# A change to a kernel

A Trainium2 kernel in raw Bass for eight cores. Each change is traced through the code before it is run; then its result is given, and at the end why.

## The inputs

From the reference program:

~~~python
D_MODEL = 1024
BATCH = 4
SEQ = 4096
DEPTH = 1
N_MEM = 256
CONV_WIDTH = D_MODEL
CONV_K = 3
POOL_WINDOWS = (2, 4, 8, 16)
POOL_GROUPS = len(POOL_WINDOWS)
POOL_WIDTH = D_MODEL
POOL_GROUP_DIM = POOL_WIDTH // POOL_GROUPS
X_HEADS = 4
X_HEAD_DIM = D_MODEL // X_HEADS
X_WIDTH = X_HEADS * X_HEAD_DIM
N_BRANCH = 3
D_FF = ((8 * D_MODEL // 3 + 255) // 256) * 256
EPS = 1e-6
IN_SPLITS = (CONV_WIDTH, CONV_WIDTH, CONV_WIDTH, POOL_WIDTH, X_WIDTH, D_MODEL, D_MODEL, D_MODEL)
D_IN = sum(IN_SPLITS)
kernel_name = "hybrid_gated_conv_pool_memxattn_block"
def setup_inputs(seed: int = 0) -> dict:
    key = jax.random.key(seed)
    ks = jax.random.split(key, 20)
    f32 = jnp.float32
    L = DEPTH
    def nrm(k, shape, fan_in):
        return jax.random.normal(k, shape, f32) * (fan_in ** -0.5)
    def gain(k, shape):
        return 1.0 + 0.05 * jax.random.normal(k, shape, f32)
    return {
        "x": jax.random.normal(ks[0], (BATCH, SEQ, D_MODEL), f32),
        "mem": jax.random.normal(ks[1], (BATCH, N_MEM, D_MODEL), f32),
        "norm_mix": gain(ks[2], (L, D_MODEL)),
        "w_in": nrm(ks[3], (L, D_MODEL, D_IN), D_MODEL),
        "conv_w": nrm(ks[4], (L, CONV_K, CONV_WIDTH), CONV_K),
        "w_conv_out": nrm(ks[5], (L, CONV_WIDTH, D_MODEL), CONV_WIDTH),
        "w_pool": nrm(ks[6], (L, POOL_GROUPS, POOL_GROUP_DIM, POOL_GROUP_DIM), POOL_GROUP_DIM),
        "pool_scale": gain(ks[7], (L, POOL_WIDTH)),
        "norm_mem": gain(ks[8], (L, D_MODEL)),
        "w_kv": nrm(ks[9], (L, D_MODEL, 2 * X_WIDTH), D_MODEL),
        "w_xattn_out": nrm(ks[10], (L, X_WIDTH, D_MODEL), X_WIDTH),
        "w_out": nrm(ks[11], (L, D_MODEL, D_MODEL), D_MODEL),
        "norm_ffn": gain(ks[12], (L, D_MODEL)),
        "w_gate": nrm(ks[13], (L, D_MODEL, D_FF), D_MODEL),
        "w_up": nrm(ks[14], (L, D_MODEL, D_FF), D_MODEL),
        "w_down": nrm(ks[15], (L, D_FF, D_MODEL), D_FF),
        "norm_final": gain(ks[16], (D_MODEL,)),
    }
~~~

## The kernel

This version passes the check below. Parts that the changes do not touch are left out, as marked.

~~~python
import numpy as np
import concourse.bass as bass
import concourse.mybir as mybir
from concourse.bass_utils import run_bass_kernel_spmd
F32 = mybir.dt.float32
BF16 = mybir.dt.bfloat16
AF = mybir.ActivationFunctionType
ALU = mybir.AluOpType
AX = mybir.AxisListType
P = 128
D = 1024
KC = 8
# ... lines 13 to 18 left out
NT = TM // P
# ... lines 20 to 27 left out
B_A, C_A, U_A, G_A, G_P, G_X = 0, 1, 2, 5, 6, 7
# ... lines 29 to 32 left out
XS = ("S1", "S2", "S3")
class Steps:
# ... lines 35 to 37 left out
    def handle(self, sem):
        if sem not in self.handles:
            self.handles[sem] = self.nc.alloc_semaphore(sem)
# ... lines 41 to 49 left out
    def at(self, *step):
        sem, value = self.known["over"][step] if self.known else ("counting", 1)
        return self.handle(sem), value
# ... lines 53 to 55 left out
    def wait_ge(self, sem, value):
        if self.passed.get(sem.name, 0) < value:
            self.passed[sem.name] = value
            self.engine.wait_ge(sem, value)
# ... lines 60 to 75 left out
def ring_places():
    place, before, holder = {}, {}, {}
# ... lines 78 to 87 left out
    def conv(hf, g):
        new(*[("in", hf, o, g) for o in (C_A, U_A, B_A)])
# ... lines 90 to 141 left out
def emit(nc, known):
    steps = Steps(nc, known)
    done, dma, at = steps.done, steps.dma, steps.at
# ... lines 145 to 208 left out
    def part(product, n):
# ... lines 210 to 252 left out
    h_sums = {"S1": atoms(40, 2), "S2": atoms(42, 2), "S3": wx[1], "S4": wx[0]}
    pair_sets = {"C": ((1, C_A), (1, U_A)), "X": ((1, G_X), None), "A": ((1, G_A), (1, G_P))}
    def pair_slots(q, g):
        return tuple(("PC", 1, g) if p is None else ("in",) + p + (g,) for p in pair_sets[q])
    def pair_sum(q, j, n):
        k = ("T1", "T2", "T3", "T4").index(n)
        if q == "C":
# ... lines 260 to 263 left out
    def pair_kept(q):
        return T[4][:, 0:TM] if q == "C" else xb(3)
    def pair_odd_tile(q, j):
        if q == "C":
# ... lines 268 to 282 left out
    def tensor(engine):
# ... lines 284 to 309 left out
        def first_c(j, k):
            off, n = FIRST[k]
            o = PS[:, (3 * j + k) * 512:(3 * j + k) * 512 + n]
            room(("C", 0, j, k), 1, 3 * j + k)
            pe.wait_ge(*at("loaded", ("in", 0, C_A, 0)))
            for i in ((0, 1, 2, 3), (4, 5, 6), (7, 8))[k]:
                pe.wait_ge(*at("h", 0, i))
            matmuls([(o, lw(("in", 0, C_A, 0), kc, j * P), h_view(0, kc, off - HALO, n), kc == 0, kc == KC - 1)
                     for kc in range(KC)]).then_inc(
                *done("conv_ps", ("C", 0, j, k), *([("used", ("in", 0, C_A, 0))] if (j, k) == (1, 2) else [])))
# ... lines 320 to 325 left out
        def project(kind, hf, j, slot, sem, history=False):
            pe.wait_ge(*at("loaded", slot))
            for i in range(NT):
                pe.wait_ge(*at("h", hf, i + 1 if hf == 0 else i))
            over_tokens((kind, hf, j), slot, j % 2, lambda kc, a, n: h_view(hf, kc, a, n), history).then_inc(
                *done(sem, (kind, hf, j), *([("used", slot)] if j % 2 else [])))
# ... lines 332 to 334 left out
        def kv(v):
            for hlf in range(2):
# ... lines 337 to 339 left out
                for g in range(2):
                    pe.wait_ge(*at("loaded", ("kv", 4 * v + 2 * hlf + g)))
# ... lines 342 to 345 left out
        def a_fold():
            for n in range(8):
# ... lines 348 to 350 left out
                pe.wait_ge(*at("loaded", ("qT", h)))
# ... lines 352 to 355 left out
        def fold(g, which, hlf):
            slot = ("pT", g) if which == 0 else ("xo", g)
            b = room(("fold", g, which, hlf), 2)
            pe.wait_ge(*at("loaded", slot))
# ... lines 360 to 387 left out
        def merge_chunk(hf, j):
            g = j // 2
            project("Ga", hf, j, ("in", hf, G_A, g), "merge_ps")
            pe.wait_ge(*at("loaded", ("co", hf, g)))
            pe.wait_ge(*at("z", hf, 7))
            over_tokens(("co", hf, j), ("co", hf, g), j % 2, lambda kc, a, n: zT[:, kc, a:a + n], False).then_inc(
                *done("merge_ps", ("co", hf, j), *([("used", ("co", hf, g))] if j % 2 else [])))
            project("PC", hf, j, ("PC", hf, g), "merge_ps", hf == 0)
            project("Gp", hf, j, ("in", hf, G_P, g), "merge_ps")
            project("Gx", hf, j, ("in", hf, G_X, g), "merge_ps")
            pe.wait_ge(*at("loaded", ("VO", hf, g)))
            for i in range(NT):
                pe.wait_ge(*at("pt", hf, i))
            over_tokens(("VO", hf, j), ("VO", hf, g), j % 2, lambda kc, a, n: V_PT[hf][:, kc, a:a + n], False).then_inc(
                *done("merge_ps", ("VO", hf, j), *([("used", ("VO", hf, g))] if j % 2 else [])))
        def pair_product(q, name, j, bk, w, x, first, *used):
            ins = None
            for k in range(4):
                ins = engine.matmul(bank(bk), w(k), x(k), start=first and k == 0, stop=k == 3, skip_group_check=True)
            ins.then_inc(*done("pair_ps", (q + name, j), *used))
        def pair_plain(slot, kh, j):
            return lambda k: lw(slot, kh * 4 + k, j % 2 * P)
        def pair_summed(q, j, n):
            return lambda k: pair_sum(q, j, n)[:, k * P:(k + 1) * P]
        def h_plain(tk, kh):
            return lambda k: HB[:, kh * 4 + k, tk * 512:(tk + 1) * 512]
        def h_summed(n):
            return lambda k: h_sums[n][:, k * 512:(k + 1) * 512]
        def pair_begin(q, j):
            even = pair_slots(q, j // 2)[0]
            b = banks.turn(3)
            room((q + " even", j), 1, b)
            pe.wait_ge(*at("loaded", even))
            pe.wait_ge(*at("pair sums", q, j))
            for p in range(2):
                pe.wait_ge(*at("h sums", p))
            pair_product(q, "P1", j, b, pair_plain(even, 0, j), h_plain(0, 0), True)
            room((q + " odd", j), 1, b + 2)
            pair_product(q, "P5", j, b + 2, pair_summed(q, j, "T1"), h_summed("S1"), True)
        def pair_middle(q, j):
            even, odd = pair_slots(q, j // 2)
            b = banks.base[(q + " even", j)]
            banks.put((q + " seeded", j), b + 1, 1)
            pe.wait_ge(*at(q + "P1 copied", j))
            pair_product(q, "P6", j, b + 1, pair_summed(q, j, "T2"), h_summed("S2"), False)
            pair_product(q, "P2", j, b, pair_plain(even, 1, j), h_plain(0, 1), False, *([("used", even)] if j % 2 else []))
            pe.wait_ge(*at(q + "P5 kept", j))
            pair_product(q, "P3", j, b + 2, pair_plain(odd, 1, j), h_summed("S4"), False, *([("used", odd)] if j % 2 else []))
            pe.wait_ge(*at(q + "P1+P6 kept", j))
            pair_product(q, "P7", j, b + 1, pair_summed(q, j, "T3"), h_summed("S3"), False)
        def pair_end(q, j):
            pe.wait_ge(*at(q + " odd 2", j))
            pair_product(q, "P4", j, banks.base[(q + " seeded", j)], pair_summed(q, j, "T4"), h_plain(1, 1), False)
        def merge_pairs(j):
            g = j // 2
            pair_begin("X", j)
            pair_middle("X", j)
            pair_begin("A", j)
            pair_end("X", j)
            pair_middle("A", j)
            pe.wait_ge(*at("loaded", ("co", 1, g)))
            pe.wait_ge(*at("z", 1, 7))
            over_tokens(("co", 1, j), ("co", 1, g), j % 2, lambda kc, a, n: zT[:, kc, a:a + n], False).then_inc(
                *done("merge_ps", ("co", 1, j), *([("used", ("co", 1, g))] if j % 2 else [])))
            pair_end("A", j)
            pe.wait_ge(*at("loaded", ("VO", 1, g)))
            for i in range(NT):
                pe.wait_ge(*at("pt", 1, i))
            over_tokens(("VO", 1, j), ("VO", 1, g), j % 2, lambda kc, a, n: V_PT[1][:, kc, a:a + n], False).then_inc(
                *done("merge_ps", ("VO", 1, j), *([("used", ("VO", 1, g))] if j % 2 else [])))
        def o_tile(hf, i):
            b = room(("o", hf, i), 2, 6 if hf else None)
            for q in range(4):
                pe.wait_ge(*at("loaded", ("wo", hf, q)))
            pe.wait_ge(*at("merged", hf, 7))
            matmuls([(bank(b + nb), V_M[hf][:, kc, i * P:(i + 1) * P],
                      rg(("wo", hf, nb * 2 + kc // 4), (kc % 4) * 512, (kc % 4 + 1) * 512), kc == 0, kc == KC - 1)
# ... lines 465 to 477 left out
        def gate_up(hf, c, between):
# ... lines 479 to 484 left out
            def sums(n):
                return lambda k: ring[:, PLACE[("xs", n)], k * 512:(k + 1) * 512]
            room(("guA", hf, c), 1, bA)
            pe.wait_ge(*at("w sums", hf, c))
            pe.wait_ge(*at("x sums", hf, 3))
            product("P1", hf, c, bA, ws(0), x_plain(0, 0), True)
            room(("guY", hf, c), 1, bY)
            product("P5", hf, c, bY, we(0), sums("S1"), True)
# ... lines 493 to 497 left out
            product("P6", hf, c, bC, ws(1024), sums("S2"), False)
# ... lines 499 to 502 left out
            product("P7", hf, c, bC, we(512), sums("S3"), False)
# ... lines 504 to 555 left out
        for jj in range(2):
            project("U", 0, jj, ("in", 0, U_A, 0), "conv_ps", True)
            project("B", 0, jj, ("in", 0, B_A, 0), "conv_ps")
# ... lines 559 to 562 left out
        def conv(hf, j, a=None, b=None, c=None):
            g = j // 2
            project("C", hf, j, ("in", hf, C_A, g), "conv_ps", hf == 0)
            if a:
                a()
            project("U", hf, j, ("in", hf, U_A, g), "conv_ps", hf == 0)
            if b:
                b()
            project("B", hf, j, ("in", hf, B_A, g), "conv_ps")
            if c:
                c()
        conv(0, 2)
        a_fold()
        conv(0, 3)
        for j in range(4, 8):
            k = 2 * (j - 4)
            def ahead(j=j, k=k):
                if j >= 6:
                    fold(0, j - 6, 0)
                    fold(0, j - 6, 1)
                score(0, k)
            conv(0, j, a=ahead, c=lambda k=k: score(0, k + 1))
            if j == 4:
                kv(1)
        for j in range(8):
            merge_chunk(0, j)
            if j in (0, 2, 4):
                for which in range(2):
                    for hlf in range(2):
                        fold(j // 2 + 1, which, hlf)
        for j in range(8):
            pair_begin("C", j)
            pair_middle("C", j)
            if j < 3:
                o_tile(0, 3 * j)
            elif j >= 4:
                score(1, 2 * (j - 4))
            if j != 3:
                pair_end("C", j)
            if j < 3:
                o_tile(0, 3 * j + 1)
            project("B", 1, j, ("in", 1, B_A, j // 2), "conv_ps")
            if j == 3:
                pair_end("C", j)
            if j < 2:
                o_tile(0, 3 * j + 2)
            elif j >= 4:
                score(1, 2 * (j - 4) + 1)
        for j in range(8):
            merge_pairs(j)
        for hf in range(2):
            for c in range(NF):
                gate_up(hf, c, lambda: o_tile(1, 2 * c - 5) if hf == 0 and 3 <= c <= 6 else None)
                if hf == 0 and 2 <= c <= 5:
                    o_tile(1, 2 * c - 4)
            banks.next = 6
            for i in range(NT):
                down(hf, i)
    def scalar(engine):
        act = Engine(engine)
        def fn(out, in_, func, **kw):
            return engine.activation(out=out, in_=in_, func=func, **kw)
        def root(norm, n=1, rows=P):
            return fn(st(norm, 1, n, rows), st(norm, 0, n, rows), AF.Sqrt, bias=EPS, scale=1.0 / D)
        def a_squares(i):
            src, rows = a_source(i)
            act.wait_ge(*at("x", i))
            if i >= 3:
                act.wait_ge(*at("a root", i - 3))
            fn(T[(2, 3, 5)[i % 3]][:rows, 0:D], src, AF.Square, accum_out=st(("a", i), 0, 1, rows)).then_inc(
                *done("norm_act", ("a squared", i)))
            act.wait_ge(*at("a squared", i))
# ... lines 635 to 649 left out
        for j in range(2):
            act.wait_ge(*at("gain", 1) if j == 0 else at("a root", 8))
            for k, (off, n) in enumerate(FIRST):
                act.wait_ge(*at("C", 0, j, k))
                fn(ca_of(j)[:, off:off + n], part(("C", 0, j, k), n), AF.Copy).then_inc(
                    *done("conv_act", ("C kept", 0, j) if k == 2 else ("C part", j, k), ("emptied", ("C", 0, j, k))))
# ... lines 656 to 662 left out
        def keep_c(hf, j):
            act.wait_ge(*at("C", hf, j))
# ... lines 665 to 668 left out
            fn(like(ca_of(j)[:, lo_of(hf):TH], hf), projected(("C", hf, j), hf), AF.Copy).then_inc(
                *done("conv_act", ("C kept", hf, j), ("emptied", ("C", hf, j))))
        def tap0(hf, j):
            act.wait_ge(*at("CU", hf, j))
            act.wait_ge(*at("small"))
            if j >= 1:
                act.wait_ge(*at("z", hf, j - 1))
            engine.mul(out=T[2][:, 0:TM], in_=T[1][:, HALO - 2:HALO - 2 + TM], mul=cw(j, 0)).then_inc(
                *done("conv_act", ("tap 0", hf, j)))
        def keep_b(j):
            act.wait_ge(*at("B", 0, j))
# ... lines 680 to 683 left out
            fn(T[4][:, 0:TM], of(("B", 0, j)), AF.Copy).then_inc(
                *done("conv_act", ("B kept", j), ("emptied", ("B", 0, j))))
        for j in range(2):
            tap0(0, j)
# ... lines 688 to 698 left out
        def softmax(hf, i):
            ex, c = T[5 + i % 2], (i % 4) * 12
            act.wait_ge(*at("maximum", hf, i))
            if i >= 2:
                act.wait_ge(*at("probabilities", hf, i - 2))
            elif hf == 1:
                act.wait_ge(*(at("CU", 1, 3) if i else at("CP4", 3)))
            else:
                act.wait_ge(*at("a normed", 0))
            for h in range(4):
                ins = fn(ex[:, h * 256:(h + 1) * 256], quarter(("score", hf, i), h), AF.Exp, bias=sm[:, c + h:c + h + 1],
                         scale=1.0, accum_out=sm[:, c + 4 + h:c + 5 + h])
            ins.then_inc(*done("exp_act", ("exp", hf, i), ("emptied", ("score", hf, i))))
# ... lines 712 to 721 left out
        for j in range(2, 8):
            keep_c(0, j)
            if j >= 4:
                if j >= 6:
                    fold0(0, j - 6)
                softmax(0, 2 * (j - 4))
            tap0(0, j)
            keep_b(j)
            if j >= 4:
                softmax(0, 2 * (j - 4) + 1)
# ... lines 732 to 789 left out
            fn(hbt(user)[:, :], src, AF.Square, accum_out=st(name, 0)).then_inc(*done("norm_act", ("squared",) + name))
            act.wait_ge(*at("squared", *name))
            root(name).then_inc(*done("norm_act", ("root",) + name))
        def o_norm(i):
            act.wait_ge(*at("x1", 0, i))
            norm2(("c", 0, i), ("o", i), xb(i))
        def pair_keep(q, j):
            b = banks.base[(q + " even", j)]
            act.wait_ge(*at(q + "P1", j))
            for old in sorted(banks.old[(q + " seeded", j)], key=str):
                act.wait_ge(*at("emptied", old))
            fn(bank(b + 1), bank(b), AF.Copy).then_inc(*done("pair_act", (q + "P1 copied", j)))
            act.wait_ge(*at(q + "P5", j))
            if q == "C":
                act.wait_ge(*(at("C odd 2", j - 1) if j else at("pooled", 0, 7)))
            elif q == "A":
                act.wait_ge(*at("X odd 2", j))
            elif j >= 1:
                act.wait_ge(*at("A odd 2", j - 1))
            else:
                act.wait_ge(*at("x1 stored", 0, NT - 1))
                act.wait_ge(*at("normed", "o", NT - 1))
            fn(pair_kept(q)[:, L], bank(b + 2), AF.Copy).then_inc(*done("pair_act", (q + "P5 kept", j)))
        def pair_keep_2(q, j):
            act.wait_ge(*at(q + "P6", j))
            fn(pair_kept(q)[:, R], bank(banks.base[(q + " seeded", j)]), AF.Copy).then_inc(
                *done("pair_act", (q + "P1+P6 kept", j)))
        def keep_pair_c(j):
            pair_keep("C", j)
            pair_keep_2("C", j)
            act.wait_ge(*at("CP4", j))
            if j >= 2:
                act.wait_ge(*at("CU", 1, j - 2))
            else:
                act.wait_ge(*at("merged", 0, 7))
            fn(ca_of(j)[:, HALO:TH], of(("C even", j)), AF.Copy).then_inc(
                *done("conv_act", ("C kept", 1, j), ("emptied", ("C even", j)), ("emptied", ("C seeded", j))))
        for j in range(4):
            keep_pair_c(j)
            if 3 * j < NT:
                o_norm(3 * j)
            tap0(1, j)
            for i in range(3 * j + 1, min(3 * j + 3, NT)):
                o_norm(i)
        for j in range(4, 8):
            keep_pair_c(j)
            softmax(1, 2 * (j - 4))
            tap0(1, j)
            softmax(1, 2 * (j - 4) + 1)
        def pair_gate(q, j, tile):
            act.wait_ge(*at(q + "P4", j))
            fn(T[tile][:, 0:TM], of((q + " even", j)), AF.Sigmoid).then_inc(
                *done("gate_act", ("G" + q.lower() + " gate", 1, j), ("emptied", (q + " even", j)),
                      ("emptied", (q + " seeded", j))))
        def merge_pairs(j):
            pair_keep("X", j)
            pair_keep_2("X", j)
            if j >= 1:
                act.wait_ge(*at("pooled", 1, j - 1))
            else:
                act.wait_ge(*at("merged", 0, 7))
            act.wait_ge(*at("up stash", j))
            fn(T[4][:, HALO - 16:HALO], ust[:, j, :], AF.Copy).then_inc(*done("gate_act", ("history", j)))
            pair_keep("A", j)
            if j >= 1:
                act.wait_ge(*at("merged", 1, j - 1))
            else:
                act.wait_ge(*at("z", 1, 7))
            pair_gate("X", j, 2)
            pair_keep_2("A", j)
            act.wait_ge(*at("A odd 1", j))
            act.wait_ge(*at("A odd 2", j))
            fn(T[1][:, 0:TM], T[1][:, 0:TM], AF.Sigmoid).then_inc(*done("gate_act", ("Gp gate", 1, j)))
            if j >= 1:
                act.wait_ge(*at("A merged", 1, j - 1))
            else:
                act.wait_ge(*at("CU", 1, 6))
            pair_gate("A", j, 0)
        for j in range(8):
            merge_pairs(j)
        def silu(hf, c):
            out = T[roles(hf, c)[2]]
            act.wait_ge(*at("P2", hf, c))
            act.wait_ge(*at("P4", hf, c))
            if c >= 2:
# ... lines 875 to 917 left out
        def last_tile():
            q, i = TMP_OF[("y", 1, NT - 1)], NT - 1
            c = STAT[("y", 1, i)]
            for k, (c0, n) in enumerate(LASTB):
                act.wait_ge(*at("y part", k))
                fn(T[1][:, c0:c0 + n], T[q][:, c0:c0 + n], AF.Square, accum_out=stat[:, c + k:c + k + 1]).then_inc(
                    *done("norm_act", ("y part squared", k)))
            act.wait_ge(*at("y mean 2"))
            act.wait_ge(*at("y part squared", 2))
# ... lines 927 to 947 left out
    def vector(engine):
# ... lines 949 to 993 left out
            engine.reciprocal(out=st(("mem", mt), 2), in_=st(("mem", mt), 1)).then_inc(*done("norm_dve", ("mem rstd", mt)))
            dve.wait_ge(*at("mem rstd", mt))
            dve.wait_ge(*at("second gain"))
            scaled(hbt(("tpm", mt))[:, :], xb(2 + mt), ("mem", mt), 1).then_inc(*done("norm_dve", ("mem normed", mt)))
        def c_times_u(hf, j):
            lo = lo_of(hf)
            if j >= 1:
                dve.wait_ge(*at("z", hf, j - 1))
            elif hf == 0:
                dve.wait_ge(*at("gain", 1))
            else:
                dve.wait_ge(*at("merged", 0, 7))
            if hf == 1:
                engine.tensor_copy(out=T[1][:, HALO - 2:HALO], in_=pst[:, j, :]).then_inc(*done("conv_dve", ("CU before", j)))
            dve.wait_ge(*at("C kept", hf, j))
            if hf == 0:
                dve.wait_ge(*at("U", 0, j))
                tt(like(T[1][:, lo:TH], 0), thirds(("U", 0, j)), like(ca_of(j)[:, lo:TH], 0), ALU.mult).then_inc(
                    *done("conv_dve", ("CU", 0, j), ("emptied", ("U", 0, j))))
            else:
                dve.wait_ge(*at("C odd 1", j))
                dve.wait_ge(*at("C odd 2", j))
                tt(T[1][:, HALO:TH], pair_odd_tile("C", j), ca_of(j)[:, HALO:TH], ALU.mult).then_inc(
                    *done("conv_dve", ("CU", 1, j)))
            dve.wait_ge(*at("CU", hf, j))
            if hf == 0:
                engine.tensor_copy(out=pst[:, j, :], in_=T[1][:, TH - 2:TH]).then_inc(*done("conv_dve", ("CU stash", j)))
            dve.wait_ge(*at("tap 0", hf, j))
            for k in (1, 2):
                engine.scalar_tensor_tensor(out=T[2][:, 0:TM], in0=T[1][:, HALO - 2 + k:HALO - 2 + k + TM], scalar=cw(j, k),
                                            in1=T[2][:, 0:TM], op0=ALU.mult, op1=ALU.add).then_inc(
                    *done("conv_dve", ("tap", k, hf, j)))
                dve.wait_ge(*at("tap", k, hf, j))
        def times_b(hf, j):
            if hf == 0:
                dve.wait_ge(*at("B kept", j))
                tt(zT[:, j, :], T[4][:, 0:TM], T[2][:, 0:TM], ALU.mult).then_inc(*done("conv_dve", ("z", 0, j)))
            else:
                dve.wait_ge(*at("B", 1, j))
                if j == 0:
                    dve.wait_ge(*at("co", 0, 7))
                tt(zT[:, j, :], of(("B", 1, j)), T[2][:, 0:TM], ALU.mult).then_inc(
                    *done("conv_dve", ("z", 1, j), ("emptied", ("B", 1, j))))
        for j in range(2):
            c_times_u(0, j)
            times_b(0, j)
            if j == 0:
                dve.wait_ge(*at("tpm", 1))
                engine.tensor_copy(out=memT[:, :, P:2 * P],
                                   in_=bank(banks.base[("tpm", 1)]).bitcast(BF16).rearrange("p (k t) -> p k t", k=8)).then_inc(
                    *done("take_dve", ("memT", 1), ("emptied", ("tpm", 1))))
        def maximum(hf, i):
            c = (i % 4) * 12
            dve.wait_ge(*at("score", hf, i))
            if i >= 4:
                dve.wait_ge(*at("exp", hf, i - 4))
            engine.tensor_reduce(out=sm[:, c:c + 4], in_=of(("score", hf, i)).rearrange("p (h m) -> p h m", h=4),
                                 axis=AX.X, op=ALU.max, negate=True).then_inc(*done("soft_dve", ("maximum", hf, i)))
        def probabilities(hf, i):
            c, ex, user = (i % 4) * 12, T[5 + i % 2], ("pt", hf, i)
            dve.wait_ge(*at("exp", hf, i))
            engine.reciprocal(out=sm[:, c + 8:c + 12], in_=sm[:, c + 4:c + 8]).then_inc(*done("soft_dve", ("1/sum", hf, i)))
            dve.wait_ge(*at("1/sum", hf, i))
            dve.wait_ge(*at(*hb_last(user)))
            tt(hbt(user).rearrange("p (h m) -> p h m", h=4), ex[:, 0:D].rearrange("p (h m) -> p h m", h=4),
               sm[:, c + 8:c + 12].unsqueeze(2).broadcast_to((P, 4, 256)), ALU.mult).then_inc(
                *done("soft_dve", ("probabilities", hf, i)))
        def fold1(g, which):
            slot = (("PC", "VO")[which], 0, g)
            dve.wait_ge(*at("fold", g, which, 1))
            if BEFORE[slot]:
                dve.wait_ge(*at("used", BEFORE[slot]))
                if BEFORE[slot][0] in ("PC", "VO"):
                    dve.wait_ge(*at("stored", BEFORE[slot]))
            dve.wait_ge(*at("folded 0", g, which))
            engine.tensor_copy(out=rg(slot, 1024, 2048), in_=of(("fold", g, which, 1))).then_inc(
                *done("take_dve", ("loaded", slot), ("emptied", ("fold", g, which, 1))))
        for j in range(2, 8):
            if j >= 4:
                k = 2 * (j - 4)
                if j >= 6:
                    fold1(0, j - 6)
                if k:
                    probabilities(0, k - 1)
                maximum(0, k)
            c_times_u(0, j)
            times_b(0, j)
            if j >= 4:
                probabilities(0, k)
                maximum(0, k + 1)
            if j == 2:
                for n in range(1, 8, 2):
                    dve.wait_ge(*at("afold", n))
                    engine.tensor_scalar(out=mT[:, 4:8, (n // 2) * 256:(n // 2 + 1) * 256],
                                         in0=of(("afold", n)).rearrange("p (k m) -> p k m", k=4),
                                         scalar1=1.0 / 16.0, scalar2=None, op0=ALU.mult).then_inc(
                        *done("take_dve", ("A", n), ("emptied", ("afold", n))))
        def h_sum(part):
            c = slice(part * 256, part * 256 + 256)
            x11, x12, x21, x22 = [h_block(tk, kh)[:, :, c] for tk in range(2) for kh in range(2)]
            out = {m: h_sums[m].rearrange("p (k t) -> p k t", k=4)[:, :, c] for m in h_sums}
            for i in (2 * part, 2 * part + 1, 2 * part + 4, 2 * part + 5):
                dve.wait_ge(*at("h", 1, i))
            for which in range(2):
                dve.wait_ge(*at("fold", 3, which, 1))
            tt(out["S1"], x21, x22, ALU.add).then_inc(*done("sum_dve", ("h S1", part)))
            tt(out["S3"], x11, x21, ALU.subtract).then_inc(*done("sum_dve", ("h S3", part)))
            dve.wait_ge(*at("h S1", part))
            tt(out["S2"], out["S1"], x11, ALU.subtract).then_inc(*done("sum_dve", ("h S2", part)))
            dve.wait_ge(*at("h S2", part))
            tt(out["S4"], x12, out["S2"], ALU.subtract).then_inc(*done("sum_dve", ("h sums", part)))
        def pair_sums(q, j):
            even, odd = pair_slots(q, j // 2)
            b11, b21, b12, b22 = [pair_block(s, kh, j) for s in (even, odd) for kh in range(2)]
            out = {n: pair_sum(q, j, n).rearrange("p (k n) -> p k n", k=4) for n in ("T1", "T2", "T3", "T4")}
            dve.wait_ge(*at("loaded", even))
            dve.wait_ge(*at("loaded", odd))
            if q == "C" and j == 0:
                dve.wait_ge(*at("A+P", 0, 7))
            elif q == "C" and j == 4:
                dve.wait_ge(*at("x1 stored", 0, NT - 1))
                dve.wait_ge(*at("normed", "o", NT - 1))
            elif j >= 1:
                dve.wait_ge(*at(q + "P4", j - 1))
            else:
                i = NT - 4 if q == "X" else NT - 3
                dve.wait_ge(*at("x1 stored", 0, i))
                dve.wait_ge(*at("normed", "o", i))
            tt(out["T1"], b12, b11, ALU.subtract).then_inc(*done("sum_dve", ("T1", q, j)))
            tt(out["T3"], b22, b12, ALU.subtract).then_inc(*done("sum_dve", ("T3", q, j)))
            dve.wait_ge(*at("T1", q, j))
            tt(out["T2"], b22, out["T1"], ALU.subtract).then_inc(*done("sum_dve", ("T2", q, j)))
            dve.wait_ge(*at("T2", q, j))
            tt(out["T4"], b21, out["T2"], ALU.subtract).then_inc(*done("sum_dve", ("pair sums", q, j)))
        def pair_odd(q, j, k):
            out, kept = pair_odd_tile(q, j), pair_kept(q)
            if k == 1:
                dve.wait_ge(*at(q + "P3", j))
                dve.wait_ge(*at(q + "P1+P6 kept", j))
                if q == "C":
# ... lines 1134 to 1141 left out
                tt(out[:, L], bank(banks.base[(q + " odd", j)]), kept[:, R], ALU.add).then_inc(
                    *done("pair_dve", (q + " odd 1", j), ("emptied", (q + " odd", j))))
            else:
                dve.wait_ge(*at(q + "P7", j))
                dve.wait_ge(*at(q + "P5 kept", j))
                tt(out[:, R], bank(banks.base[(q + " seeded", j)]), kept[:, L], ALU.add).then_inc(
                    *done("pair_dve", (q + " odd 2", j)))
# ... lines 1149 to 1153 left out
        def a_merged(hf, j):
# ... lines 1155 to 1158 left out
            else:
                dve.wait_ge(*at("z", hf, 7))
                dve.wait_ge(*at("probabilities", hf, 7))
# ... lines 1162 to 1183 left out
        def merge_chunk(hf, j):
# ... lines 1185 to 1199 left out
            if j == 7:
                pair_sums("C", 0)
# ... lines 1202 to 1206 left out
        def pooled(hf, j):
            grp, w, up = j // 2, 2 << (j // 2), T[4]
            sums, last, free = pool_tiles(w)
            for src, dst, k in sums:
# ... lines 1211 to 1226 left out
        def x_sums(hf, p):
# ... lines 1228 to 1233 left out
            tt(x_sum("S1", p), x21, x22, ALU.add)
            tt(x_sum("S3", p), x11, x21, ALU.subtract).then_inc(*done("sum_dve", ("x sums taken", hf, p)))
            dve.wait_ge(*at("x sums taken", hf, p))
            tt(x_sum("S2", p), x_sum("S1", p), x11, ALU.subtract).then_inc(*done("sum_dve", ("x S2", hf, p)))
            dve.wait_ge(*at("x S2", hf, p))
            tt(x21, x12, x_sum("S2", p), ALU.subtract).then_inc(*done("sum_dve", ("x sums", hf, p)))
        probabilities(0, 7)
        for j in range(8):
            merge_chunk(0, j)
        def o_add(hf, i):
            dve.wait_ge(*at("o", hf, i))
            dve.wait_ge(*at("o x", hf, i))
            tt(xb(i), of(("o", hf, i)), xb(i), ALU.add).then_inc(*done("res_dve", ("x1", hf, i), ("emptied", ("o", hf, i))))
        def norm2(user, name, src):
            dve.wait_ge(*at("root", *name))
            engine.reciprocal(out=st(name, 2), in_=st(name, 1)).then_inc(*done("norm_dve", ("rstd",) + name))
            dve.wait_ge(*at("rstd", *name))
            dve.wait_ge(*at("third gain"))
            scaled(hbt(user)[:, :], src, name, 0).then_inc(*done("norm_dve", ("normed",) + name))
        def o_step(i):
            if 1 <= i <= NT:
                norm2(("c", 0, i - 1), ("o", i - 1), xb(i - 1))
            if i < NT:
                o_add(0, i)
        for j in range(4):
            pair_odd("C", j, 1)
            pair_odd("C", j, 2)
            if 3 * j <= NT + 1:
                o_step(3 * j)
            c_times_u(1, j)
            pair_sums("C", j + 1)
            if j < 3:
                o_step(3 * j + 1)
            times_b(1, j)
            if j < 3:
                o_step(3 * j + 2)
        for j in range(4, 8):
            k = 2 * (j - 4)
            if k:
                probabilities(1, k - 1)
            pair_odd("C", j, 1)
            pair_odd("C", j, 2)
            maximum(1, k)
            c_times_u(1, j)
            if j < 7:
                pair_sums("C", j + 1)
            times_b(1, j)
            probabilities(1, k)
            maximum(1, k + 1)
            if j >= 6:
                pair_sums(("X", "A")[j - 6], 0)
        def w_sum_a(hf, c):
            s = ("gu", hf, c)
            quads = rg(s, 0, SW).rearrange("p (a b) -> p a b", a=4)
            dve.wait_ge(*at("loaded", s))
            if c >= 2:
                dve.wait_ge(*at("P7", hf, c - 2))
            tt(wx[c % 2][:, 0:1024].rearrange("p (a b) -> p a b", a=2), quads[:, 2:4, :], quads[:, 0:4:2, :],
               ALU.subtract).then_inc(*done("sum_dve", ("w T1 T3", hf, c)))
            dve.wait_ge(*at("w T1 T3", hf, c))
            tt(rg(s, 1024, 1536), rg(s, 1536, 2048), wx[c % 2][:, 0:512], ALU.subtract).then_inc(
                *done("sum_dve", ("w T2", hf, c)))
        def w_sum_b(hf, c):
            s = ("gu", hf, c)
            dve.wait_ge(*at("w T2", hf, c))
            if c >= 2:
                dve.wait_ge(*at("P4", hf, c - 2))
            tt(wx[c % 2][:, 1024:1536], rg(s, 512, 1024), rg(s, 1024, 1536), ALU.subtract).then_inc(
                *done("sum_dve", ("w sums", hf, c)))
        def merge_pairs(j):
            if j >= 1:
                x_merged(1, j - 1)
            pair_odd("X", j, 1)
            pair_odd("X", j, 2)
            dve.wait_ge(*at("X odd 1", j))
            dve.wait_ge(*at("X odd 2", j))
            dve.wait_ge(*at("history", j))
            po = pooled(1, j)
            if 2 <= j <= 5:
                x_sums(0, j - 2)
            pair_odd("A", j, 1)
            pair_odd("A", j, 2)
            if j < 7:
                pair_sums("X", j + 1)
            p_gated(1, j, po)
            if j < 7:
                pair_sums("A", j + 1)
            else:
                dve.wait_ge(*at("AP3", 7))
                w_sum_a(0, 0)
                w_sum_b(0, 0)
            a_merged(1, j)
            p_added(1, j, po)
        probabilities(1, 7)
        for j in range(8):
            merge_pairs(j)
        x_merged(1, 7)
        def y_tile(hf, i):
            return T[TMP_OF[("y", hf, i)]][:, 0:D]
        def last_norm(hf, i):
            dve.wait_ge(*at("y root", hf, i))
            engine.reciprocal(out=st(("y", hf, i), 2), in_=st(("y", hf, i), 1)).then_inc(*done("norm_dve", ("y rstd", hf, i)))
            dve.wait_ge(*at("y rstd", hf, i))
            dve.wait_ge(*at("fourth gain"))
            scaled(y_tile(hf, i), y_tile(hf, i), ("y", hf, i), 1).then_inc(*done("norm_dve", ("y normed", hf, i)))
        def activated(hf, c):
            up, si = roles(hf, c)[1:]
            dve.wait_ge(*at("silu", hf, c))
            dve.wait_ge(*at("up 1", hf, c))
            dve.wait_ge(*at("up 2", hf, c))
            if hf == 1 and c == 0:
                dve.wait_ge(*at("down", 0, NT - 1))
            tt(actT[:, c, :], T[si][:, 0:TM], T[up][:, 0:TM], ALU.mult).then_inc(*done("ffn_dve", ("act", hf, c)))
        def up_1(hf, c):
            kept, up = roles(hf, c)[:2]
            dve.wait_ge(*at("P3", hf, c))
            dve.wait_ge(*at("P1+P6 kept", hf, c))
            if hf == 1 and c < 2:
                dve.wait_ge(*at("out", 0, (5, 4)[c]))
            tt(T[up][:, L], bank(banks.base[("guY", hf, c)]), T[kept][:, R], ALU.add).then_inc(
                *done("ffn_dve", ("up 1", hf, c), ("emptied", ("guY", hf, c))))
        def up_2(hf, c):
# ... lines 1356 to 1394 left out
        def last_tile():
# ... lines 1396 to 1398 left out
            for k, (c0, n) in enumerate(LASTB):
                y = T[q][:, c0:c0 + n]
                dve.wait_ge(*at("down", 1, i, k))
                tt(y, part(("down", 1, i, k), n), y, ALU.add).then_inc(*done("res_dve", ("y part", k)))
                dve.wait_ge(*at("y part", k))
                tt(T[0][:, c0:c0 + n], y, gBs[1][:, c0:c0 + n], ALU.mult).then_inc(*done("norm_dve", ("y gained", k)))
                if k == 1:
                    dve.wait_ge(*at("y part squared", 1))
# ... lines 1407 to 1417 left out
        for hf in range(2):
# ... lines 1419 to 1424 left out
    def gpsimd(engine):
        pool = Engine(engine)
        def load(slot, src):
# ... lines 1428 to 1432 left out
            engine.dma_start(out=rg(slot, 0, SW), in_=src).then_inc(*dma("slot%d" % PLACE[slot], ("loaded", slot)))
        def load_in(hf, o, g):
            load(("in", hf, o, g), w_in_d[4 * o + g])
        def load_conv(hf, g):
            for o in (C_A, U_A, B_A):
# ... lines 1438 to 1443 left out
        load_in(0, B_A, 0)
# ... lines 1445 to 1493 left out
    def sync(engine):
# ... lines 1495 to 1511 left out
        def turn_probabilities(hf, i):
            sp.wait_ge(*at("probabilities", hf, i))
# ... lines 1514 to 1518 left out
        def store_fold(g, which):
            slot, scr = (("PC", "VO")[which], 0, g), (pc_scr, vo_scr)[which]
            sp.wait_ge(*at("loaded", slot))
# ... lines 1522 to 1529 left out
        def load_o(hf, i):
            if hf == 0 and i < 4:
                sp.wait_ge(*at("b normed", i + 4))
            elif hf == 0 or i < 4:
                sp.wait_ge(*at("x1 stored", 0, i - 4 if hf == 0 else i + 4))
                sp.wait_ge(*at("normed", "o", i - 4 if hf == 0 else i + 4))
                if hf == 1 and i != 2:
                    sp.wait_ge(*{0: at("XP4", 7), 1: at("AP4", 7), 3: at("A odd 2", 7)}[i])
# ... lines 1538 to 1644 left out
        for hf in range(2):
# ... lines 1646 to 1662 left out
def _host_inputs(inputs):
# ... lines 1664 to 1666 left out
    B, S, _ = x.shape
# ... lines 1668 to 1713 left out
    return in_maps, (B, S)
_CACHE = {}
def kernel(**inputs):
    in_maps, (B, S) = _host_inputs(inputs)
# ... lines 1718 to 1721 left out
    out = np.empty((B, S, D), np.float32)
# ... lines 1723 to 1726 left out
~~~

## The check

Each version is built for the chip and then run in the instruction-level simulator with its race detector on. The run must end, and the outputs must be finite and agree with the reference within bounds. A version can fail by a data race, a semaphore race, a deadlock, NaN or inf, wrong values, a read of memory that it has not written, or a refusal by the build. The simulator fills memory that was never written with NaN and refuses most reads of bytes that still belong to an earlier tile.

## Change 1, to the kernel above

~~~diff
--- before.py
+++ after.py
@@ -591,19 +591,16 @@
                     for hlf in range(2):
                         fold(j // 2 + 1, which, hlf)
         for j in range(8):
+            project("B", 1, j, ("in", 1, B_A, j // 2), "conv_ps")
             pair_begin("C", j)
             pair_middle("C", j)
             if j < 3:
                 o_tile(0, 3 * j)
             elif j >= 4:
                 score(1, 2 * (j - 4))
-            if j != 3:
-                pair_end("C", j)
+            pair_end("C", j)
             if j < 3:
                 o_tile(0, 3 * j + 1)
-            project("B", 1, j, ("in", 1, B_A, j // 2), "conv_ps")
-            if j == 3:
-                pair_end("C", j)
             if j < 2:
                 o_tile(0, 3 * j + 2)
             elif j >= 4:
~~~

### Trace

1. The diff has one hunk, in the tensor queue's second-half C loop.
 - First part: `project("B", 1, j, ...)` moves from after the second `o_tile` to before `pair_begin("C", j)`. It touches the PSUM rotation, the semaphore `conv_ps` and the ring slot ("in", 1, B_A, j // 2).
 - Second part: the special case for j == 3 goes, and `pair_end("C", j)` is unconditional at the old usual place. No shape or operand changes.

2. The j == 3 special case first. The old order put `pair_end` after B at j = 3; now it follows `pair_middle` directly. At j = 3 no `o_tile` and no `score` runs (`j < 3`, `j >= 4`). `pair_end` waits `at("C odd 2", 3)`, which vector posts after "P7" and "P5 kept". P7 is already issued in `pair_middle`, and scalar posts "P5 kept" in `pair_keep`. Nothing there depends on B, so this part adds no cycle of its own.

3. Operands of the earlier B. `project` waits `loaded` for its slot and `h` (1, 0..7). `pair_begin` right after it waits `h sums`, and `h_sum` itself waits `h` for half 1, so no new tensor is needed. When the B slot is loaded relative to the C slots is in lines left out, so that stays open.

4. Who empties B? Vector: `tt(zT[:, j, :], of(("B", 1, j)), ...)` in `times_b(1, j)` posts `("emptied", ("B", 1, j))`. Until then its two banks are held (TM columns in 512-column banks, as `of` beside the two-bank `room` users shows). Vector's order for j = 0 is: `pair_odd` 1, `pair_odd` 2, `o_step(0)`, `c_times_u(1, 0)`, `pair_sums("C", 1)`, `o_step(1)`, `times_b(1, 0)`, `o_step(2)`. So `o_step(0)` and `o_step(1)` both stand before the line that frees B.

5. What do those steps need? `o_step(i)` for i < NT calls `o_add(0, i)`, whose first line is `dve.wait_ge(*at("o", 0, i))`. That is posted by the tensor queue's `o_tile(0, i)`. So vector cannot reach `times_b(1, 0)` before the tensor queue has finished `o_tile(0, 0)` and `o_tile(0, 1)`.

6. Can the tensor queue issue those tiles while B is held? New tensor order at j = 0: B (2 banks), C even/seeded/odd (`banks.turn(3)`), `o_tile(0, 0)` (2), `pair_end`, `o_tile(0, 1)` (2). That is 2 + 3 + 2 + 2 = 9 banks, and the PSUM has 8 per partition. The body of `turn` is left out; its name, `banks.next = 6` and contiguous use point to a rotation that restarts at 0 when a block does not fit.
 - Start 2: B 2-3, C 4-6, o0 0-1 (7 does not fit two), o1 2-3: on B.
 - Start 0: B 0-1, C 2-4, o0 5-6, o1 0-1: on B.
 - Start 4: B 4-5, C 0-2, o0 3-4: already on B.
 - Start 6: B 6-7, C 0-2, o0 3-4, o1 5-6: on B.
 - Odd starts: 1 gives B 1-2 and o1 0-1; 3 gives B 3-4 and o1 2-3; 5 gives B 5-6 and o1 5-6; 7 restarts at 0.
 Every start puts o0 or o1 on a bank of B.

7. What does `room` do with an old holder? Its body is left out, but `pair_keep` shows the scheme for banks: `for old in sorted(banks.old[...])`, then a wait on `at("emptied", old)`. `o_tile` calls `room(("o", hf, i), 2, None)`, so the tensor queue stops on emptied ("B", 1, 0).

8. The circle: tensor waits before `o_tile(0, 1)` (or 0) for `times_b(1, 0)`; vector waits in `o_add(0, 1)` (or 0) for that tile. Both queues keep program order, so neither passes.

9. Did the old order avoid it? From start 2: C 2-4, o0 5-6, o1 0-1, then B 2-3, waiting on C even and C seeded, emptied by scalar's `keep_pair_c`. That needs "CP4", already issued, and no later tensor work. B came after o1, and only o2 followed; vector's `o_step(2)` stands after `times_b`. The order agreed on both queues.

10. Later trips: j = 1 repeats the pattern with `o_step(3)` and `o_step(4)` before `times_b(1, 1)`. For j ≥ 4, `maximum(1, k)` also precedes `times_b`, but j = 0 stops first.

11. Forecast: the waits close a cycle between the tensor and vector queues at j = 0, whatever the rotation's start. No race or wrong value is met before it. The remaining doubt is the unseen `turn` and `room`.

Verdict before the run: it deadlocks (chance of passing: 6 in 100).

### Result

The version deadlocked.

~~~text
DeadlockException: Deadlock detected!
simulate(): machine quiescent with 5 timeline(s) still parked — deadlock:
  Core 0: PE waits for DVE, DVE waits for PE.
  Core 0: PE is stuck at I-2225 (EventSemaphore, just before kernel.py:293): conv_dve (Sem111) is 44 and must be >= 45. DVE I-7815 (TensorTensor, kernel.py:948) would add 1, but comes 4 instructions after I-7811, where DVE is stuck; 35 more instructions would add to it.
  Core 0: DVE is stuck at I-7811 (EventSemaphore, just before kernel.py:948): o_ps (Sem135) is 1 and must be >= 2. PE I-2241 (Matmult, kernel.py:293) would add 1, but comes 16 instructions after I-2225, where PE is stuck; 14 more instructions would add to it.
  Core 0: PL is stuck at I-9527 (EventSemaphore, just before kernel.py:1430): o_ps (Sem135) is 1 and must be >= 8. PE I-2241 (Matmult, kernel.py:293) would add 1, but comes 16 instructions after I-2225, where PE is stuck; 14 more instructions would add to it.
  Core 0: SP is stuck at I-9790 (EventSemaphore, just before kernel.py:1540): res_dve (Sem137) is 1 and must be >= 2. DVE I-7813 (TensorTensor, kernel.py:948) would add 1, but comes 2 instructions after I-7811, where DVE is stuck; 32 more instructions would add to it.
  Core 0: ACT is stuck at I-6364 (EventSemaphore, just before kernel.py:621): res_dve (Sem137) is 1 and must be >= 2. DVE I-7813 (TensorTensor, kernel.py:948) would add 1, but comes 2 instructions after I-7811, where DVE is stuck; 32 more instructions would add to it.
~~~

## Trying a fix

Steps 6 and 8 found this fault. PE at I-2225 needs `conv_dve` 45, added by DVE I-7815, the `tt` of `times_b(1, 0)`; DVE at I-7811 needs `o_ps` 2, added by PE I-2241 in `o_tile(0, 1)`. The repair must keep B's banks clear of both o tiles: issue B after `pair_middle`.

~~~diff
--- before.py
+++ after.py
@@ -592,7 +592,7 @@
                         fold(j // 2 + 1, which, hlf)
         for j in range(8):
-            project("B", 1, j, ("in", 1, B_A, j // 2), "conv_ps")
             pair_begin("C", j)
             pair_middle("C", j)
+            project("B", 1, j, ("in", 1, B_A, j // 2), "conv_ps")
             if j < 3:
                 o_tile(0, 3 * j)
~~~

B, `o_tile(0, 3 * j)` and `o_tile(0, 3 * j + 1)` then take six banks in a row, so even one skipped bank leaves B alone. C, B and the first o tile take seven, so none lands on C before `pair_end`. The second may, after P4. The main risk is at j = 2: B now precedes `o_tile(0, 7)`, while PL waits for `o_ps` 8 before some load. If that load brings B's slot, a second deadlock follows; this is unlikely. Chance of passing: 83 in 100.

The patched version passed the check.

The pass confirms that no cycle is left in the simulator, at j = 2 either; the patched version was not run on a chip. The patch cures the fault, giving up only B's start ahead of the C products that come before P4. The bank counts rest on the left-out `turn`. "The repair must keep B's banks clear of both o tiles" is too strong: at j = 0 `times_b(1, 0)` could instead precede `o_step(1)` on DVE, untried.

## Why change 1 failed

The deciding rule comes from the code and the message: a queue meets its waits in program order, and B's banks return only behind a tile that needs them. The first kernel was protected by issuing B after `o_tile(0, 3 * j + 1)`, so the tiles that DVE awaits before `times_b(1, j)` never had to wait for that trip's B. A chip would hang too: the page "Debugging Trainium Hangs" of the Trainium skill names unsatisfiable semaphore waits as a cause. The failing version was not run there.

The trace in hindsight. Steps 4 to 8 hold and decided it.

Step 6 rested on a guess at `turn`, step 7 on the unseen `room`. The message settles that PE does wait for an increment from DVE before `o_tile(0, 1)`. Under step 6's wrap rule it also rules out the start of 4, where o0 would already have stopped. The actual start stays unprinted. Step 3's doubt about load order played no part in the stop, and the patched version passed with B still issued ahead of both o tiles of its trip.

To carry over. When a PSUM user moves earlier on the tensor queue, add up the banks held until its emptying step, and list what the emptying engine must wait for first. If one of those waits needs a later tensor product that rotates onto the held banks, the two queues lock.
